# A change to a kernel

A Trainium2 kernel in raw Bass. Each change is traced through the code before it is run; then its result is given, and at the end why.

## The inputs

From the reference program:

~~~python
D_MODEL = 1024
BATCH = 1
SEQ = 2048
DEPTH = 1
N_GROUPS = 5
HEAD_DIM = 64
GROUP_HEADS = 4
GROUP_W = GROUP_HEADS * HEAD_DIM
MIX_W = N_GROUPS * GROUP_W
N_MEM = 256
CHUNK = 128
CONV_K = 4
RWKV_DECAY_RANK = 16
RWKV_A_RANK = 16
EPS = 1e-6
A_COLS = (GROUP_W, GROUP_W, GROUP_W)
B_COLS = (GROUP_W, GROUP_W, GROUP_W, GROUP_HEADS, GROUP_W)
C_COLS = (2 * GROUP_W, GROUP_W, GROUP_HEADS, GROUP_HEADS, GROUP_W, GROUP_W)
D_COLS = (GROUP_W, RWKV_DECAY_RANK, GROUP_W, GROUP_W, RWKV_A_RANK, GROUP_W)
M_COLS = (GROUP_W, GROUP_W)
GROUP_COLS = (sum(A_COLS), sum(B_COLS), sum(C_COLS), sum(D_COLS), sum(M_COLS))
D_W = sum(D_COLS)
IN_COLS = sum(GROUP_COLS)
CHUNK_2 = 64
Q_BLOCK = 128
A_HEADS = 4
A_HEAD_DIM = 128
A_WIDTH = A_HEADS * A_HEAD_DIM
A_KV_RANK = 128
IDX_HEADS = 8
IDX_DIM = 64
TOPK_MAX = 256
B_HEADS = 4
B_KEY_DIM = 128
B_VAL_DIM = 128
B_WIDTH = B_HEADS * B_VAL_DIM
B_FORGET = B_HEADS * B_KEY_DIM
D_MIX = A_WIDTH + B_WIDTH
REL_BUCKETS = 32
LN_EPS = 1e-5
def setup_inputs(seed=0):
    out = dict(first_inputs(seed))
    for name, value in second_inputs(seed + 1).items():
        if name != "x":
            out[name + "_2"] = value
    return out
def setup_inputs(seed=0):
    import zlib
    import numpy as np
    out = dict(_drawn_inputs(seed))
    spreads = {}
    factors = {'sgu_norm_g': 8.0,
     'sgu_b': 3.395,
     'fox_q_g': 8.0,
     'fox_k_g': 7.457,
     'mlstm_conv_b': 8.0,
     'mlstm_i_b': 200.0,
     'rwkv_w2': 6.671,
     'rwkv_a0': 6.269,
     'rwkv_k_k': 8.0,
     'rwkv_k_a': 2.684,
     'mem_norm_g': 8.0,
     'mem_q_g': 8.0,
     'mem_k_g': 8.0,
     'w_uk_2': 3.327,
     'w_uv_2': 2.875,
     'kv_norm_g_2': 8.0,
     'rel_bias_2': 8.0,
     'lb_logits_2': 4.684,
     'hgrn_norm_g_2': 17.855,
     'ln_b_2': 2.87}
    for name, (base, spread) in spreads.items():
        noise = np.random.default_rng([zlib.crc32(name.encode()), seed]).standard_normal(out[name].shape)
        drawn = base * np.exp(spread * noise) if base else spread * noise
        out[name] = jnp.asarray(drawn.astype(out[name].dtype))
    for name, factor in factors.items():
        out[name] = (out[name] * factor).astype(out[name].dtype)
    return out
~~~

## The kernel

This version passes the check below. Parts that the changes do not touch are left out, as marked.

~~~python
from contextlib import ExitStack, contextmanager
import numpy as np
import concourse.bass as bass
from concourse import mybir
F32 = mybir.dt.float32
F32R = mybir.dt.float32r
U32 = mybir.dt.uint32
I32 = mybir.dt.int32
U16 = mybir.dt.uint16
LN_EXP, TANH_EXP = "natural_log_exp_and_others", "exp_and_others"
SILU_TANH = "silu_and_others"
BF16 = mybir.dt.bfloat16
# ... lines 13 to 15 left out
P = 128
SEQ = 2048
TILES = SEQ // P
D_MODEL = 1024
KD = D_MODEL // P
# ... lines 21 to 39 left out
COLS2 = 3784
IDX_HEADS = 8
# ... lines 42 to 45 left out
PAD = 4
GROUP = 512
LEVELS = 7
BUCKETS = 32
TAB = 2560
NEAR = 512
def shape_constants():
    p = np.arange(P)[:, None]
    f = np.arange(P)[None, :]
    cols = [p == f, p <= f, p < f, p > f]
    for l in range(LEVELS):
        half = 1 << l
# ... lines 58 to 77 left out
def bucket_table():
    rel = np.arange(TAB) - (SEQ - 1)
    nb, max_dist = BUCKETS // 2, 256
# ... lines 81 to 88 left out
class Turns:
    HALF = 76
    def __init__(self, nc):
        self.sets = [[nc.alloc_semaphore(f"turn{a}_{n}") for n in range(self.HALF)] for a in range(2)]
# ... lines 93 to 96 left out
def step(nc, names):
    turns, names = nc.turns, names.split()
    own, before = turns.sets[turns.now], turns.ranges[1 - turns.now]
# ... lines 100 to 103 left out
        def _(sp):
            sp.sem_clear(before)
        yield block, type("Signals", (), dict(zip(names, own)))
        @block.gpsimd
        def _(pool):
            pool.drain()
class Buffers:
    def __init__(self, nc, ctx, phase):
        self._nc, self._ctx, self._phase = nc, ctx, phase
    def sb(self, name, shape, dt=F32):
        t = self._ctx.enter_context(self._nc.sbuf_tensor(f"{self._phase}_{name}", shape, dt))
        return t
    def ps(self, name, shape):
        t = self._ctx.enter_context(self._nc.psum_tensor(f"{self._phase}_{name}", shape, F32))
        return t
def together(engine, name, branches):
    at = []
    for n, branch in enumerate(branches):
        if name in branch:
            steps = branch[name](engine)
            place = next(steps, None)
            if place is not None:
                at.append([place, n, steps])
    while at:
        first = min(at, key=lambda b: (b[0], b[1]))
        place = next(first[2], None)
# ... lines 130 to 141 left out
def load(nc, name, pairs):
    with step(nc, "arrived") as (block, s):
        arrived = s.arrived
        @block.sync
        def _(sp):
            for dst, src in pairs:
                sp.dma_start(dst, src, allow_slow_non_contiguous=True).then_inc(arrived, 16)
            sp.wait_ge(arrived, 16 * len(pairs))
class Split:
# ... lines 151 to 182 stand in the diff
                for slot in range(4):
# ... lines 184 to 192 stand in the diff
                        for k in range(KD):
                            if t == 0:
                                pe.wait_ge(s.w_lo, KD * g + k + 1)
                            pe.matmul(sums, hT.hi[:, k, tile], wt.hi[:, k, 0:width], start=(k == 0), stop=False)
                            pe.matmul(sums, hT.hi[:, k, tile], wt.lo[:, k, 0:width], start=False, stop=False)
                            mm = pe.matmul(sums, hT.lo[:, k, tile], wt.hi[:, k, 0:width], start=False,
                                           stop=(k == KD - 1))
# ... lines 200 to 205 stand in the diff
                    eng.wait_ge(stored[m % 4], 16 * (m // 4))
                copy(stage[:, m % 4, 0:width], acc[:, m % 4, 0:width]).then_inc(copied[m % 2], 1)
# ... lines 208 to 221 stand in the diff
                for g, (n0, width) in enumerate(groups):
                    for k in range(KD):
# ... lines 224 to 232 stand in the diff
    pass
def spans(*ranges):
    return [(n, min(512, b - n)) for a, b in ranges for n in range(a, b, 512)]
UNITS = 6
REST = [[(0, 512)], [(512, 512)], [(1024, 512)], [(D_0, 512)], [(D_0 + 512, 512)], [(1536, 260), (D_0 + 1024, 32)]]
REST_STAGES = TILES * len(REST) // UNITS
REST_WEIGHTS = {0: 1, 1: 1, 3: 2, 4: 2, 6: 3, 7: 3, 8: 4, 9: 4, 11: 5, 12: 5}
REST_SIGNALS = "gt_in0 gt_in1 gt_in2 gw_in gw_hi gw_lo g_product ga_copied gd_copied g_stored0 g_stored1 "
def rest_buffers(B, w, hT, proj, big):
    b = Named()
    b.w_v, b.hT_d, b.proj, b.big = w.rearrange("(k p) n -> p k n", p=P), hT, proj, big
    b.raw = B.sb("graw", [P, KD // 2, 512])
    b.wt = [Split(B, f"gw{n}", [P, KD, 512]) for n in range(2)]
    b.hT = Split(B, "ghT", [P, 3, KD, P])
    b.stage = B.sb("gstage", [P, 2, 512])
# ... lines 248 to 250 left out
    for a, half in enumerate((b.hT.hi, b.hT.lo)):
        sp.dma_start(half[:, u % 3].bitcast(F32), b.hT_d[t, a]).then_inc(arrived, 16)
def rest_raw(b, sp, arrived, g, half):
    for k in range(KD // 2):
        at = 0
        for c0, width in REST[g]:
            sp.dma_start(b.raw[:, k, at:at + width], b.w_v[:, half * (KD // 2) + k, c0:c0 + width]).then_inc(arrived, 16)
            at += width
def rest_round(act, pool, b, g, half, hi, lo, arrived):
    wt, width = b.wt[g % 2], sum(wd for _, wd in REST[g])
    k0 = half * (KD // 2)
    if act:
        act.wait_ge(arrived, 16 * (KD // 2) * len(REST[g]))
        for k in range(KD // 2):
            act.activation(wt.hi[:, k0 + k, 0:width], b.raw[:, k, 0:width], ACT.Copy).then_inc(hi, 1)
    if pool:
        for k in range(KD // 2):
            pool.wait_ge(hi, k + 1)
            pool.tensor_tensor(wt.lo[:, k0 + k, 0:width], b.raw[:, k, 0:width], wt.hi[:, k0 + k, 0:width].bitcast(F32),
                               ALU.subtract).then_inc(lo, 1)
def stages_setup(nc, mb, qb, b, w, proj):
    with step(nc, "arrived w_in0 w_in1 w_hi pool_lo dve_lo t_in cleared") as (block, s):
        KH, wt = KD // 2, b.wt[0]
        w_in = (s.w_in0, s.w_in1)
        def lo(eng, n, done):
            eng.wait_ge(s.w_hi, n + 1)
            eng.tensor_tensor(wt.lo[:, n], b.raw[:, n % KH], wt.hi[:, n].bitcast(F32), ALU.subtract).then_inc(done, 1)
# ... lines 278 to 291 left out
        def _(act):
            act.preload_act_table_set(LN_EXP)
            for n in range(KD):
                if n % KH == 0:
                    act.wait_ge(w_in[n // KH], 16 * KH)
                act.activation(wt.hi[:, n], b.raw[:, n % KH], ACT.Copy).then_inc(s.w_hi, 1)
        @block.vector
        def _(dve):
            dve.memset(mb.state[:], 0.0).then_inc(s.cleared, 1)
            dve.memset(mb.m_prev[:], 0.0).then_inc(s.cleared, 1)
            dve.memset(mb.vx[:, :, :, HD:], 1.0).then_inc(s.cleared, 1)
            for n in range(1, KD, 2):
                lo(dve, n, s.dve_lo)
            dve.wait_ge(s.cleared, 3)
            dve.wait_ge(s.dve_lo, KH)
        @block.gpsimd
        def _(pool):
            for n in range(0, KD, 2):
                lo(pool, n, s.pool_lo)
            pool.wait_ge(s.pool_lo, KH)
def rest_products(b, s, stage):
# ... lines 313 to 316 left out
    half = int(REST_WEIGHTS.get(stage - 1) == g_next)
    at = lambda j, part: 0.005 + 0.97 * (j + part) / UNITS
    stored = (s.g_stored0, s.g_stored1)
    gt_in = (s.gt_in0, s.gt_in1, s.gt_in2)
    def sync(sp):
# ... lines 322 to 325 left out
        for j in range(UNITS):
# ... lines 327 to 333 left out
            n0 = 0
# ... lines 335 to 345 left out
    def tensor(pe):
        for j, u in enumerate(units):
            g = u // TILES
            wt, sums = b.wt[g % 2], b.big[:, 6 + j % 2, 0:sum(wd for _, wd in REST[g])]
# ... lines 350 to 362 left out
        width = sum(wd for _, wd in REST[u // TILES])
# ... lines 364 to 389 left out
    c.ident, c.upto, c.before, c.after, c.ones = (t[:, k] for k in (IDENT, UPTO, BEFORE, AFTER, ONES))
    return c
def tokens(ap, i, n, c0, c1, pad=0):
# ... lines 393 to 410 left out
    b.tp = B.ps("gtp", [P, HEADS, P])
# ... lines 412 to 421 left out
def sgu(c, B, s, proj, mixed, i):
# ... lines 423 to 443 left out
    def vector(dve):
# ... lines 445 to 458 left out
        for h in range(HEADS):
            cols = slice(h * HD, (h + 1) * HD)
# ... lines 461 to 480 left out
def memory_buffers(B, kv):
    MT = N_MEM // P
# ... lines 483 to 494 left out
PLACES = [0, 512, 1024, 1288]
MT = N_MEM // P
def first_projection(nc, c, w, consts, proj, spilled, kv):
    NT = MT + TILES
    with ExitStack() as ctx:
        B = Buffers(nc, ctx, "fp")
        ws = Split(B, "ws", [P, KD, PLACES[3] + 512])
        raw = B.sb("raw", [P, 4, 512])
        hT = Split(B, "hT", [P, 3, KD, P])
        xt = B.sb("xt", [P, 3, D_MODEL])
# ... lines 505 to 508 left out
        stage = B.sb("stage", [P, 4, 512])
# ... lines 510 to 513 left out
        acc = B.ps("acc", [P, 4, 512])
        tp = B.ps("tp", [P, 2, KD // 2, P])
# ... lines 516 to 519 left out
        with step(nc, "const_in eps_set gains_in zeroed zero_out x_in0 x_in1 x_in2 rs normed turned copied rounded rest "
# ... lines 521 to 523 left out
            x_in, spilt = (s.x_in0, s.x_in1, s.x_in2), (s.spilt0, s.spilt1, s.spilt2)
            w_in, stored = (s.w_in0, s.w_in1, s.w_in2, s.w_in3), (s.stored0, s.stored1, s.stored2, s.stored3)
            w_lo, copied = (s.pool_lo, s.dve_lo), (s.act_copied, s.dve_copied)
# ... lines 527 to 531 left out
            def _(sp):
                def rows(j):
                    if j >= 3:
                        sp.wait_ge(s.turned, 2 * (j - 2))
                    src = w['mem'][j * P:(j + 1) * P, :] if j < MT else w['x'][(j - MT) * P:(j - MT + 1) * P, :]
                    sp.dma_start(xt[:, j % 3], src).then_inc(x_in[j % 3], 16)
                def weights(n):
                    _, src, c0, width, j = slices[n]
                    if n >= 4:
                        sp.wait_ge(w_lo[n % 2], (n - 4) // 2 + 1)
                    sp.dma_start(raw[:, n % 4, 0:width], src[j * P:(j + 1) * P, c0:c0 + width]).then_inc(w_in[n % 4], 16)
# ... lines 543 to 584 left out
            def _(act):
# ... lines 586 to 595 left out
                def slice_hi(n):
                    place, _, _, width, j = slices[n]
# ... lines 598 to 813 left out
def fox_rwkv_and_gating(nc, c, w, proj, mixed):
    A = HD + 1
    with ExitStack() as ctx:
        B = Buffers(nc, ctx, "fox")
# ... lines 818 to 826 left out
        with ExitStack() as early:
            E = Buffers(nc, early, "foxq")
# ... lines 829 to 832 left out
                def _(sp):
                    g = sgu_setup_loads(ub, sp, s.sgu_in, w)
                    for dst, src in ((gq[:, 0], w['fox_q_g']), (gq[:, 1], w['fox_k_g']), (bf[:], w['fox_f_b'])):
                        sp.dma_start(dst, row(src)).then_inc(s.gains_in, 16)
                    n = fox_prepare_loads(pb, sp, s.ahead_in, proj, 0) + sgu_loads(ub, sp, s.ahead_in, proj, 0)
                    sp.wait_ge(s.sgu_in, g)
                    sp.wait_ge(s.gains_in, 48)
                    sp.wait_ge(s.ahead_in, n)
                @block.tensor
                def _(pe):
                    pe.wait_ge(s.sgu_in, 48)
                    for h in range(HEADS):
                        t = pe.transpose(ub.tp[:, h], ub.wt[:, h], c.ident)
                    t.then_inc(s.turned, 1)
                @block.vector
                def _(dve):
                    dve.memset(carry[:], 0.0).then_inc(s.cleared, 1)
                    dve.wait_ge(s.gains_in, 48)
                    dve.tensor_scalar(gq[:, 0], gq[:, 0], HD ** -0.5, None, ALU.mult).then_inc(s.scaled, 1)
                    dve.wait_ge(s.turned, 1)
                    dve.tensor_tensor(ub.wT[:], ub.tp[:], spread(c.upto, 1, HEADS), ALU.mult).then_inc(s.masked, 1)
# ... lines 854 to 859 left out
                    def _(sp):
                        together(sp, "sync", branches)
                    @block.scalar
                    def _(act):
                        together(act, "scalar", branches)
                    @block.vector
                    def _(dve):
                        together(dve, "vector", branches)
                    @block.tensor
                    def _(pe):
                        together(pe, "tensor", branches)
# ... lines 871 to 901 left out
                def _(act):
                    together(act, "scalar", branches)
                @block.vector
                def _(dve):
                    together(dve, "vector", branches)
                @block.tensor
                def _(pe):
                    together(pe, "tensor", branches)
# ... lines 910 to 940 left out
        n, before = turns[key]
# ... lines 942 to 962 left out
    def keep(act, h):
        for p, (x, wd) in enumerate(PIECES):
            n = h * NP + p
            yield at_turn(h, p) + 0.3 * pitch
            act.wait_ge(s.f_turned, n + 1)
            if n >= 2:
                act.wait_ge(s.f_weighed, n - 1)
            act.activation(pT[:, n % 2, 0:wd // P],
                           big[:, turns["T", h, p][0], 0:wd].rearrange("p (b t) -> p b t", t=P), ACT.Copy)\
               .then_inc(s.f_kept, 1)
# ... lines 973 to 1018 left out
    def turn(pe, h, p):
        x, wd = PIECES[p]
        n = take(pe, "T", h, p)
        for t in range(wd // P):
            m = pe.transpose(big[:, n, t * P:(t + 1) * P], L[:, h % 2, x + t * P:x + (t + 1) * P], c.ident)
        m.then_inc(s.f_turned, 1)
# ... lines 1025 to 1044 left out
    b.tp = E.ps("tp", [P, 2, HEADS, P])
# ... lines 1046 to 1055 left out
    aug, sq, ss, cum, tot, tp, carry, qT, kT, gq, fb = (b.aug, b.sq, b.ss, b.cum, b.tot, b.tp, b.carry, b.qT, b.kT,
                                                        b.gq, b.fb)
# ... lines 1058 to 1078 left out
        x2 = x.rearrange("p u a h d -> p u (a h d)")
# ... lines 1080 to 1151 left out
    b.nb = B.sb("nb", [P, HEADS])
    b.M = B.sb("M", [HEADS, P])
    b.nM = B.sb("nM", [HEADS, P])
    b.rows = B.sb("rows", [HEADS, 3, P])
# ... lines 1156 to 1169 left out
    for dst, src in pairs:
# ... lines 1171 to 1180 left out
    nb, cw = b.nb, b.cw
# ... lines 1182 to 1271 left out
    M, nM, rows, tok, cd, E, kw, inter, num, sq, ss = (b.M, b.nM, b.rows, b.tok, b.cd, b.E, b.kw, b.inter, b.num,
                                                       b.sq, b.ss)
# ... lines 1274 to 1398 left out
def memory_chunk(c, b, s, proj, t0, parity, more):
    MT = N_MEM // P
# ... lines 1401 to 1403 left out
    place = lambda h: 2 * (h % 2) + h // 2
    tq = big[:, 5, 0:2 * P].rearrange("p (j t) -> p j t", j=2)
    sc = big[:, 4:6].rearrange("p b (j t) -> p (b j) t", j=2)
    tp = big[:, 4:6].rearrange("p b (j m t) -> p (b j) m t", j=2, m=MT)
# ... lines 1408 to 1486 left out
def memory_and_mlstm(nc, c, w, proj, mixed, hT, kv):
    with ExitStack() as ctx:
        B = Buffers(nc, ctx, "mm")
# ... lines 1490 to 1495 left out
        def store(sp, s, t0, parity):
            sp.dma_start(mixed[bass.ds(t0, P), 2 * GW:3 * GW], mb.h[:, parity].rearrange("p h d -> p (h d)"))\
              .then_inc(s.stored, 16)
            sp.dma_start(mixed[bass.ds(t0, P), 4 * GW:5 * GW], qb.qz[:, parity, 0:GW]).then_inc(s.stored, 16)
            sp.wait_ge(s.stored, 32)
        def stage(t):
            t0, parity, front, back, more, before = t * P, t % 2, t + 1 < TILES, t >= 0, t + 2 < TILES, t >= 1
            rest = t + 1 < REST_STAGES
# ... lines 1504 to 1515 left out
                def _(sp):
                    if before:
                        store(sp, s, t0 - P, 1 - parity)
                    together(sp, "sync", branches)
                @block.gpsimd
                def _(pool):
                    together(pool, "gpsimd", branches)
                @block.scalar
                def _(act):
                    together(act, "scalar", branches)
                @block.vector
                def _(dve):
                    together(dve, "vector", branches)
                @block.tensor
                def _(pe):
                    together(pe, "tensor", branches)
# ... lines 1532 to 1535 left out
            def _(sp):
                store(sp, s, SEQ - P, 1)
# ... lines 1538 to 1557 left out
        for dst, src in pairs:
# ... lines 1559 to 1577 left out
    b.kn = B.sb("kn", [P, GW])
# ... lines 1579 to 1595 left out
def rwkv_front(c, B, s, proj, i):
# ... lines 1597 to 1601 left out
    loT, wa, kk, kn, sq, ss, ex, X, Pm = B.loT, B.wa, B.kk, B.kn, B.sq, B.ss, B.ex, B.X, B.Pm
# ... lines 1603 to 1648 left out
    def vector(dve):
# ... lines 1650 to 1695 left out
        for h in range(HEADS):
            yield (26 + 2 * h) / N
            dve.wait_ge(s.grams, h + 1)
            ps = B.big[:, h % 2].rearrange("p (b a t) -> p b a t", b=2, a=2)
# ... lines 1700 to 1791 left out
def rwkv_back(c, B, s, i):
# ... lines 1793 to 1800 left out
    def scalar(act):
# ... lines 1802 to 1810 left out
        act.activation(y.rearrange("p (j r) d -> p j r d", j=2), pairs(both), ACT.Copy).then_inc(s.ry_kept, 1)
# ... lines 1812 to 1846 left out
    def tensor(pe):
        yield 1 / N
        pe.wait_ge(s.s0_done, 1)
        for j in range(2):
            cols = slice(j * HD, (j + 1) * HD)
# ... lines 1852 to 1865 left out
        for j in range(2):
            cols = slice(j * HD, (j + 1) * HD)
# ... lines 1868 to 1870 left out
            for r in range(2):
                h = 2 * j + r
                pe.matmul(both[:, r, cols], G[:, 0, h, 0], U[:, h], start=False, stop=False)
                m = pe.matmul(both[:, r, cols], G[:, 1, h, 0], v[:, h], start=False, stop=True)
        m.then_inc(s.ry_ps, 1)
        yield 18 / N
        pe.wait_ge(s.ry_kept, 1)
        for j in range(2):
            dst = both[:, 0, j * P:(j + 1) * P]
            pe.matmul(dst, tl[:, 2, j * P:(j + 1) * P],
                      U[:, 2 * j:2 * j + 2].rearrange("p h d -> p (h d)"), start=True, stop=False)
            m = pe.matmul(dst, tl[:, 3, j * P:(j + 1) * P], x[:, D_V + j * P:D_V + (j + 1) * P],
                          start=False, stop=True)
# ... lines 1884 to 1902 stand in the diff
        if ln:
            gb = B.sb("gb", [P, 2, D_MODEL])
# ... lines 1905 to 2052 stand in the diff
                    xu = xt.rearrange("p (n c) -> p n c", n=2)
                    if not ln:
                        dve.tensor_tensor(xu, xu, acc[:, u % 2], ALU.add)
                        dve.drain().then_inc(s.added, 1)
                        dve.drain().then_inc(s.summed, 1)
                        continue
                    for n in range(2):
                        dve.scalar_tensor_tensor(out=xu[:, n], in0=xu[:, n], scalar=ALPHA, in1=acc[:, u % 2, n],
                                                 op0=ALU.mult, op1=ALU.add)
                    dve.drain().then_inc(s.added, 1)
                    for n in range(2):
                        dve.bn_stats(st[:, n], xu[:, n])
                    dve.drain()
                    dve.bn_aggr(ag[:], st[:].rearrange("p a b -> p (a b)"))
                    dve.drain().then_inc(s.vars, 1)
                    dve.wait_ge(s.rs, u + 1)
                    dve.tensor_scalar(xt, xt, ag[:, 0:1], ag[:, 1:2], ALU.subtract, ALU.mult)
                    dve.drain()
                    if u == 0:
                        dve.wait_ge(s.par_in, 32)
# ... lines 2073 to 2087 stand in the diff
HGRN_SIGNALS = ("hx_in hf_ahead sigs h_tanhs h_silus f_done logf turned_hq hq_kept turned_hk hk_kept sums b_kept pairs own_set "
                "diffs h_exps tilde picked e_in e_out ee_done ke_t ktok_done ho_ps up_ps sqd rs hy_done ")
BIAS_SIGNALS = "bias_in flipped flip_kept "
def bias_load(bias, s, table):
    def sync(sp):
        yield 0.003
        sp.dma_start(bias[:], bass.AP(tensor=table.tensor, offset=SEQ - NEAR, ap=[[1, P], [TAB, HEADS], [1, NEAR]]))\
          .then_inc(s.bias_in, 16)
# ... lines 2096 to 2123 left out
def index_scores(c, b, s, proj, big, k):
    W = (k + 1) * P
    iq, iw, iqT, rel, score = b.iq[:, k % 2], b.iw[:, k % 2], b.iqT, b.rel, b.score[:, k % 3]
    PIECES = [(x, min(512, W - x)) for x in range(0, W, 512)]
    NP = len(PIECES)
    TURNS = [(2 * j + r, x, wd) for j in range(IDX_HEADS // 2) for x, wd in PIECES for r in range(2)]
    first = 0.06
    place = lambda n: first + (0.96 - first) * n / (IDX_HEADS * NP + 1)
# ... lines 2132 to 2137 left out
    def vector(dve):
# ... lines 2139 to 2146 left out
        for n, (h, x, wd) in enumerate(TURNS):
# ... lines 2148 to 2157 left out
            d.then_inc(s.summed, 1)
# ... lines 2159 to 2161 left out
    def scalar(act):
        yield 0.04
        act.wait_ge(s.iq_turned, 1)
        act.activation(iqT[:].rearrange("p a t -> p (a t)"), big[:, 0], ACT.Copy).then_inc(s.iq_kept, 1)
# ... lines 2166 to 2190 left out
    b.hi = B.sb("hi", [P, SEQ], U16)
    b.lo = B.sb("lo", [P, 2, SEQ], U16)
# ... lines 2193 to 2195 left out
    b.kept = B.sb("kept", [P, 2, 3])
    b.counts = B.sb("counts", [P, 16])
    b.sums = B.sb("sums", [P, 16])
# ... lines 2199 to 2204 left out
        def _(dve):
            dve.memset(b.at[:, 2:3], -32767.5).then_inc(s.start_set, 1)
SELECT_SIGNALS = "low_found "
def upper_half(c, b, s, k):
    W = (k + 1) * P
    score = b.score[:, k % 3, 0:W]
    hi, lo, counts = b.hi[:, 0:W], b.lo[:, k % 2, 0:W], b.counts
# ... lines 2212 to 2251 left out
def lower_half(c, b, s, k):
    W = (k + 1) * P
    score, sel = b.score[:, k % 3, 0:W], b.sel[:, k % 2, 0:W]
    lo, signs, eq = b.lo[:, k % 2, 0:W], b.signs[:, 0:W], b.eq[:, 0:W]
# ... lines 2256 to 2258 left out
    sums, at, way = b.sums, b.at, b.way
# ... lines 2260 to 2329 left out
def attend(c, b, s, proj, big, k):
    H, R = 4, P
    W = (k + 1) * P
# ... lines 2333 to 2337 left out
    NP = len(PIECES)
# ... lines 2339 to 2356 left out
        n, before = turns[key if len(key) > 1 else key[0]]
# ... lines 2358 to 2397 left out
    def keep(act, h):
        for p, (x, wd) in enumerate(PIECES):
            n = h * NP + p
            yield at_turn(h, p) + 0.4 * pitch
            act.wait_ge(s.turned, n + 1)
            if n >= 2:
                act.wait_ge(s.weighed, n - 1)
            act.activation(pT[:, n % 2, 0:wd // P],
                           big[:, bank("T", h, p), 0:wd].rearrange("p (b t) -> p b t", t=P), ACT.Copy)\
               .then_inc(s.kept, 1)
# ... lines 2408 to 2477 left out
    def turn(pe, h, p):
        x, wd = PIECES[p]
        n = take(pe, "T", h, p)
        for t in range(wd // P):
            m = pe.transpose(big[:, n, t * P:(t + 1) * P], b.L[:, h % 2, x + t * P:x + (t + 1) * P], c.ident)
        m.then_inc(s.turned, 1)
# ... lines 2484 to 2538 left out
        def _(act):
            act.wait_ge(s.diffd, 1)
            act.activation(lb[:], lb[:], ACT.Exp).then_inc(s.expd, 1)
# ... lines 2542 to 2557 left out
        half = 1 << l
# ... lines 2559 to 2733 left out
def second_mixers(nc, c, w, proj, mix, table, onehot):
    H, R, KEEP = 4, 128, float(TOPK)
    with ExitStack() as ctx:
        B = Buffers(nc, ctx, "ds")
# ... lines 2738 to 2744 left out
        with ExitStack() as early:
            E = Buffers(nc, early, "dp")
# ... lines 2747 to 2777 left out
                def _(act):
                    act.wait_ge(s.squares, 1)
                    rstd(act, c, ss[:], R).then_inc(s.rs, 1)
# ... lines 2781 to 2795 left out
                def _(sp):
                    sp.wait_ge(s.bias_kept, 1)
                    sp.dma_start(table, tb[:]).then_inc(s.table_out, 16)
                    sp.wait_ge(s.table_out, 16)
# ... lines 2800 to 2809 left out
            def _(sp):
                n = index_loads(ib, sp, s.arrived, proj, TILES - 1) + attend_loads(ab, sp, s.arrived, proj, TILES - 1)
                n += hgrn_loads(hb, sp, s.arrived, proj, 0)
                sp.wait_ge(s.arrived, n)
        order = list(range(TILES - 1, -1, -1))
        for k in range(TILES + 4):
# ... lines 2816 to 2824 left out
            with step(nc, names) as (block, s):
# ... lines 2826 to 2840 left out
                def _(sp):
                    stores = 0
                    if k >= 4:
                        t = order[k - 4]
                        sp.dma_start(mix[t * P:(t + 1) * P, 0:512], ab.q[:, t % 2]).then_inc(s.stored, 16)
                        stores += 1
                    if 1 <= k <= TILES:
                        t = k - 1
                        sp.dma_start(mix[t * P:(t + 1) * P, 512:1024], hb.y[:, t % 2].rearrange("p h d -> p (h d)"))\
                          .then_inc(s.stored, 16)
                        stores += 1
                    if stores:
                        sp.wait_ge(s.stored, 16 * stores)
                    together(sp, "sync", branches)
                @block.gpsimd
                def _(pool):
                    together(pool, "gpsimd", branches)
                @block.scalar
                def _(act):
                    together(act, "scalar", branches)
                @block.vector
                def _(dve):
                    together(dve, "vector", branches)
                @block.tensor
                def _(pe):
                    together(pe, "tensor", branches)
def program(nc, t, consts, onehot, out):
    w = {n: (v[0] if v.shape[0] == 1 else v) for n, v in t.items()}
    out = out[0]
    def scratch(name, shape):
        return nc.dram_tensor(name, shape, F32, kind="Internal").ap()
    proj1, mixed1 = scratch("proj1", [SEQ + PAD, COLS1]), scratch("mixed1", [SEQ, MIX1])
    x2 = scratch("x2", [SEQ, D_MODEL])
    proj2, mixed2 = scratch("proj2", [SEQ, COLS2]), scratch("mixed2", [SEQ, D_MODEL])
    table = scratch("table", [HEADS, TAB])
    turned = nc.dram_tensor("turned", [TILES, 2, P, KD, P], F32, kind="Internal").ap()
    nc.turns = Turns(nc)
    with ExitStack() as ctx:
        c = constant_buffers(nc, ctx)
        with ExitStack() as own:
            kv = memory_values(Buffers(nc, own, "kv"))
            first_projection(nc, c, w, consts, proj1, turned, kv)
# ... lines 2883 to 2891 stand in the diff
INPUTS = """x mem norm_g w_in w_out sgu_norm_g sgu_w sgu_b fox_q_g fox_k_g fox_f_b mlstm_conv_w mlstm_conv_b
mlstm_i_b mlstm_f_b mlstm_out_g rwkv_mu rwkv_w0 rwkv_w2 rwkv_a0 rwkv_a2 rwkv_k_k rwkv_k_a rwkv_r_k rwkv_ln_g
mem_norm_g mem_w_kv mem_q_g mem_k_g w_in_2 w_uk_2 w_uv_2 kv_norm_g_2 rel_bias_2 lb_logits_2 hgrn_norm_g_2 w_o_2
ln_g_2 ln_b_2""".split()
def kernel(**inputs):
    import concourse.bacc as bacc
    from concourse.bass_utils import run_bass_kernel_spmd
    nc = bacc.Bacc("TRN2", target_bir_lowering=False, num_devices=1)
# ... lines 2900 to 2912 left out
~~~

## The check

Each version is built for the chip and then run in the instruction-level simulator with its race detector on. The run must end, and the outputs must be finite and agree with the reference within bounds. A version can fail by a data race, a semaphore race, a deadlock, NaN or inf, wrong values, a read of memory that it has not written, or a refusal by the build. The simulator fills memory that was never written with NaN and refuses most reads of bytes that still belong to an earlier tile.

## Change 1, to the kernel above

~~~diff
--- before.py
+++ after.py
@@ -151,32 +151,43 @@
     def __init__(self, B, name, shape):
         self.hi = B.sb(f"{name}_hi", shape, F32R)
         self.lo = B.sb(f"{name}_lo", shape, F32R)
-def gemm(nc, c, hT, w, out, groups, name, pad):
+def second_projection(nc, c, x, w, out, groups, raw):
     w_v = w.rearrange("(k p) n -> p k n", p=P)
     with ExitStack() as ctx:
-        B = Buffers(nc, ctx, name)
-        raw = B.sb("w", [P, KD, 512])
+        B = Buffers(nc, ctx, "g2")
+        hT = Split(B, "hT", [P, KD, SEQ])
+        xt = B.sb("xt", [P, 3, D_MODEL // 2])
+        tp = B.ps("tp", [P, 2, KD // 2, P])
         wt = Split(B, "ws", [P, KD, 512])
         stage = B.sb("stage", [P, 4, 512])
         acc = B.ps("acc", [P, 4, 512])
-        with step(nc, "w_in w_hi w_lo w_free product act_copied dve_copied stored0 stored1 stored2 stored3") \
+        with step(nc, "w_in w_hi w_lo w_free product act_copied dve_copied stored0 stored1 stored2 stored3 "
+                      "x_in0 x_in1 x_in2 turned x_hi x_lo") \
                 as (block, s):
             stored = (s.stored0, s.stored1, s.stored2, s.stored3)
-            copied = (s.act_copied, s.dve_copied)
+            copied, x_in = (s.act_copied, s.dve_copied), (s.x_in0, s.x_in1, s.x_in2)
             @block.sync
             def _(sp):
                 def weights(g):
                     n0, width = groups[g]
                     for k in range(KD):
-                        if g:
-                            sp.wait_ge(s.w_lo, KD * (g - 1) + k + 1)
+                        sp.wait_ge(s.w_lo, KD * (g - 1) + k + 1)
                         sp.dma_start(raw[:, k, 0:width], w_v[:, k, n0:n0 + width]).then_inc(s.w_in, 16)
-                weights(0)
+                def half_rows(v):
+                    t, c0 = v // 2, v % 2 * 512
+                    if v >= 3:
+                        sp.wait_ge(s.turned, v - 2)
+                    sp.dma_start(xt[:, v % 3], x[t * P:(t + 1) * P, c0:c0 + 512]).then_inc(x_in[v % 3], 16)
+                for v in range(5):
+                    half_rows(v)
                 for g, (n0, width) in enumerate(groups):
                     for t in range(TILES):
                         m = g * TILES + t
+                        if g == 0:
+                            for v in range(2 * t + 5, min(2 * t + 7, 2 * TILES)):
+                                half_rows(v)
                         sp.wait_ge(copied[m % 2], m // 2 + 1)
-                        sp.dma_start(out[pad + t * P:pad + (t + 1) * P, n0:n0 + width], stage[:, m % 4, 0:width])\
+                        sp.dma_start(out[t * P:(t + 1) * P, n0:n0 + width], stage[:, m % 4, 0:width])\
                           .then_inc(stored[m % 4], 16)
                         if t == 1 and g + 1 < len(groups):
                             weights(g + 1)
@@ -184,9 +195,23 @@
                     sp.wait_ge(stored[slot], 16 * TILES * len(groups) // 4)
             @block.tensor
             def _(pe):
+                def turn(t):
+                    for half in range(2):
+                        v = 2 * t + half
+                        pe.wait_ge(x_in[v % 3], 16 * (v // 3 + 1))
+                        if t:
+                            pe.wait_ge(s.x_lo, 2 * (t - 1) + half + 1)
+                        for k in range(4):
+                            m = pe.transpose(tp[:, half, k], xt[:, v % 3, k * P:(k + 1) * P], c.ident)
+                        m.then_inc(s.turned, 1)
+                turn(0)
                 for g, (n0, width) in enumerate(groups):
                     for t in range(TILES):
                         m = g * TILES + t
+                        if g == 0 and t + 1 < TILES:
+                            turn(t + 1)
+                        if g == 0:
+                            pe.wait_ge(s.x_lo, 2 * (t + 1))
                         if m >= 4:
                             pe.wait_ge(copied[m % 2], (m - 4) // 2 + 1)
                         tile, sums = slice(t * P, (t + 1) * P), acc[:, m % 4, 0:width]
@@ -200,6 +225,17 @@
                             if t == TILES - 1 and k < KD - 1:
                                 mm.then_inc(s.w_free, 1)
                         mm.then_inc(s.product, 1)
+            def tile_hi(act, t):
+                for half in range(2):
+                    act.wait_ge(s.turned, 2 * t + half + 1)
+                    act.activation(hT.hi[:, 4 * half:4 * half + 4, t * P:(t + 1) * P], tp[:, half], ACT.Copy)\
+                       .then_inc(s.x_hi, 1)
+            def tile_lo(dve, t):
+                for half in range(2):
+                    place = (slice(None), slice(4 * half, 4 * half + 4), slice(t * P, (t + 1) * P))
+                    dve.wait_ge(s.x_hi, 2 * t + half + 1)
+                    dve.tensor_tensor(hT.lo[place], tp[:, half], hT.hi[place].bitcast(F32), ALU.subtract)\
+                       .then_inc(s.x_lo, 1)
             def copy_out(eng, copy, m, width):
                 eng.wait_ge(s.product, m + 1)
                 if m >= 4:
@@ -208,14 +244,19 @@
             @block.scalar
             def _(act):
                 for g, (n0, width) in enumerate(groups):
-                    act.wait_ge(s.w_in, 16 * KD * (g + 1))
+                    if g:
+                        act.wait_ge(s.w_in, 16 * KD * g)
                     for k in range(KD):
                         if g and k < KD - 1:
                             act.wait_ge(s.w_free, (KD - 1) * (g - 1) + k + 1)
                         elif g:
                             act.wait_ge(s.product, TILES * g)
                         act.activation(wt.hi[:, k, 0:width], raw[:, k, 0:width], ACT.Copy).then_inc(s.w_hi, 1)
+                        if g == 0 and k in (4, 7):
+                            tile_hi(act, (k - 4) // 3)
                     for t in range(0, TILES, 2):
+                        for u in (t + 2, t + 3) if g == 0 and t + 3 < TILES else ():
+                            tile_hi(act, u)
                         copy_out(act, lambda o, i: act.activation(o, i, ACT.Copy), g * TILES + t, width)
             @block.vector
             def _(dve):
@@ -224,9 +265,16 @@
                         dve.wait_ge(s.w_hi, KD * g + k + 1)
                         dve.tensor_tensor(wt.lo[:, k, 0:width], raw[:, k, 0:width],
                                           wt.hi[:, k, 0:width].bitcast(F32), ALU.subtract).then_inc(s.w_lo, 1)
+                        if g == 0 and k in (4, 7):
+                            tile_lo(dve, (k - 4) // 3)
+                    if g == 0:
+                        tile_lo(dve, 2)
                     if g:
                         copy_out(dve, dve.tensor_copy, g * TILES - 1, groups[g - 1][1])
                     for t in range(1, TILES - 1, 2):
+                        for u in (t + 2, t + 3) if g == 0 else ():
+                            if u < TILES:
+                                tile_lo(dve, u)
                         copy_out(dve, dve.tensor_copy, g * TILES + t, width)
                 copy_out(dve, dve.tensor_copy, TILES * len(groups) - 1, groups[-1][1])
 class Named:
@@ -1884,19 +1932,18 @@
         m.then_inc(s.st_ps, 1)
     return {"scalar": scalar, "vector": vector, "tensor": tensor}
 ALPHA = 2.0 ** 0.25
-def project_out(nc, c, mix, w_out, x_old, x_out, name, turned_out=None, ln=None):
+def project_out(nc, c, mix, w_out, x_old, x_out, name, ln=None, ahead=()):
     K = mix.shape[1] // P
     KB = [(k, min(4, K - k)) for k in range(0, K, 4)]
     nb = len(KB)
+    def passed(u, b):
+        return 2 * b + u + 1 if u < 2 else (nb - 1) * u + b + 1
     with ExitStack() as ctx:
         B = Buffers(nc, ctx, name)
-        wo = B.sb("wo", [P, K if not ln else 2, D_MODEL])
-        if ln:
-            ws = Split(B, "ws", [P, K, D_MODEL])
-            mS = Split(B, "mS", [P, K, P])
-        m = B.sb("m", [P, K * P])
         x = B.sb("x", [P, 3, D_MODEL])
-        mT = mS.hi if ln else B.sb("mT", [P, K, P])
+        ws = Split(B, "ws", [P, K, D_MODEL])
+        mS = Split(B, "mS", [P, 2, K, P])
+        m = B.sb("m", [P, 2, K * P])
         tp = B.ps("tp", [P, nb, 4, P])
         acc = B.ps("acc", [P, 2, 2, 512])
         loads = []
@@ -1905,148 +1952,131 @@
             st = B.sb("st", [P, 2, 6])
             ag = B.sb("ag", [P, 2])
             loads += [(gb[:, 0], row(ln[0])), (gb[:, 1], row(ln[1]))]
-        else:
-            tq = B.ps("tq", [P, 4, P])
-        with step(nc, "w_in0 w_in1 w_in2 par_in m_in x_in0 x_in1 x_in2 turned kept passed prod added summed vars rs "
-                      "stored0 stored1 stored2 x_turned x_hi x_lo w_hi w_lo kept_lo wa_in wb_in") as (block, s):
+        with step(nc, "w_in0 w_in1 w_in2 w_hi w_lo par_in ahead_in m_in0 m_in1 x_in0 x_in1 x_in2 turned kept kept_lo "
+                      "passed prod added summed vars rs stored0 stored1 stored2") as (block, s):
             x_in, stored = (s.x_in0, s.x_in1, s.x_in2), (s.stored0, s.stored1, s.stored2)
-            w_in = (s.w_in0, s.w_in1, s.w_in2)
-            w_v = w_out.rearrange("(k p) n -> p k n", p=P)
+            w_in, m_in = (s.w_in0, s.w_in1, s.w_in2), (s.m_in0, s.m_in1)
             @block.sync
             def _(sp):
+                def columns(u):
+                    if u >= 2:
+                        sp.wait_ge(s.turned, nb * (u - 1))
+                    sp.dma_start(m[:, u % 2], mix[u * P:(u + 1) * P, :]).then_inc(m_in[u % 2], 16)
+                def rows(u):
+                    if u >= 3:
+                        sp.wait_ge(stored[u % 3], 16 * (u // 3))
+                    sp.dma_start(x[:, u % 3], x_old[u * P:(u + 1) * P, :]).then_inc(x_in[u % 3], 16)
                 def store(u):
                     sp.wait_ge(s.summed, u + 1)
                     sp.dma_start(x_out[u * P:(u + 1) * P, :], x[:, u % 3]).then_inc(stored[u % 3], 16)
+                columns(0)
+                for k in range(K):
+                    if k >= 3:
+                        sp.wait_ge(s.w_lo, k - 2)
+                    sp.dma_start(x[:, k % 3], w_out[k * P:(k + 1) * P, :]).then_inc(w_in[k % 3], 16)
+                    if k == 0:
+                        columns(1)
+                sp.wait_ge(s.w_lo, K)
+                rows(0)
+                rows(1)
+                columns(2)
+                rows(2)
+                for dst, src in loads:
+                    sp.dma_start(dst, src).then_inc(s.par_in, 16)
                 for u in range(TILES):
-                    if u:
-                        sp.wait_ge(s.turned, nb * u)
-                    sp.dma_start(m[:], mix[u * P:(u + 1) * P, :]).then_inc(s.m_in, 16)
-                    if u == 0:
-                        for k in range(0 if ln else K):
-                            sp.dma_start(wo[:, k], w_v[:, k]).then_inc(w_in[k // 4], 16)
-                        for k in range(K if ln else 0):
-                            if k >= 2:
-                                sp.wait_ge(s.w_lo, k - 1)
-                            sp.dma_start(wo[:, k % 2], w_v[:, k]).then_inc((s.wa_in, s.wb_in)[k % 2], 16)
-                    if u >= 3:
-                        store(u - 3)
-                        sp.wait_ge(stored[u % 3], 16 * (u // 3))
-                        if not ln:
-                            sp.wait_ge(s.x_turned, 2 * (u - 2))
-                    sp.dma_start(x[:, u % 3], x_old[u * P:(u + 1) * P, :]).then_inc(x_in[u % 3], 16)
-                    if u == 1:
-                        for dst, src in loads:
-                            sp.dma_start(dst, src).then_inc(s.par_in, 16)
-                for u in range(TILES - 3, TILES):
+                    if u + 3 < TILES:
+                        columns(u + 3)
                     store(u)
+                    if u + 3 < TILES:
+                        rows(u + 3)
+                    if u == 4:
+                        for dst, src in ahead:
+                            sp.dma_start(dst, src).then_inc(s.ahead_in, 16)
                 for slot in range(3):
                     sp.wait_ge(stored[slot], 16 * len(range(slot, TILES, 3)))
+                if ahead:
+                    sp.wait_ge(s.ahead_in, 16 * len(ahead))
             @block.tensor
             def _(pe):
                 def turn(u):
-                    pe.wait_ge(s.m_in, 16 * (u + 1))
+                    pe.wait_ge(m_in[u % 2], 16 * (u // 2 + 1))
                     for b, (k0, kn) in enumerate(KB):
                         if u:
-                            pe.wait_ge(s.kept_lo if ln else s.kept, nb * (u - 1) + b + 1)
+                            pe.wait_ge(s.kept_lo, nb * (u - 1) + b + 1)
                         for k in range(kn):
-                            t = pe.transpose(tp[:, b, k], m[:, (k0 + k) * P:(k0 + k + 1) * P], c.ident)
+                            t = pe.transpose(tp[:, b, k], m[:, u % 2, (k0 + k) * P:(k0 + k + 1) * P], c.ident)
                         t.then_inc(s.turned, 1)
-                def multiply(u, b):
-                    k0, kn = KB[b]
-                    pe.wait_ge(s.kept_lo if ln else s.kept, nb * u + b + 1)
-                    if u == 0 and not ln:
-                        pe.wait_ge(w_in[b], 16 * kn)
-                    if u >= 2 and b == 0:
-                        pe.wait_ge(s.added, u - 1)
+                def products(u, k):
+                    for n in range(2):
+                        cols, sums = slice(n * 512, (n + 1) * 512), acc[:, u % 2, n]
+                        pe.matmul(sums, mS.hi[:, u % 2, k], ws.hi[:, k, cols], start=(k == 0), stop=False)
+                        pe.matmul(sums, mS.hi[:, u % 2, k], ws.lo[:, k, cols], start=False, stop=False)
+                        t = pe.matmul(sums, mS.lo[:, u % 2, k], ws.hi[:, k, cols], start=False, stop=(k == K - 1))
+                    return t
+                turn(0)
+                turn(1)
+                for b, (k0, kn) in enumerate(KB):
+                    if b == nb - 1:
+                        turn(2)
+                    pe.wait_ge(s.kept_lo, nb + b + 1)
                     for k in range(k0, k0 + kn):
-                        if ln and u == 0:
-                            pe.wait_ge(s.w_lo, k + 1)
-                        for n in range(2 if ln else 0):
-                            cols, sums = slice(n * 512, (n + 1) * 512), acc[:, u % 2, n]
-                            pe.matmul(sums, mS.hi[:, k], ws.hi[:, k, cols], start=(k == 0), stop=False)
-                            pe.matmul(sums, mS.hi[:, k], ws.lo[:, k, cols], start=False, stop=False)
-                            t = pe.matmul(sums, mS.lo[:, k], ws.hi[:, k, cols], start=False, stop=(k == K - 1))
-                        for n in range(0 if ln else 2):
-                            t = pe.matmul(acc[:, u % 2, n], mT[:, k], wo[:, k, n * 512:(n + 1) * 512],
-                                          start=(k == 0), stop=(k == K - 1))
-                    t.then_inc(s.passed if b < nb - 1 else s.prod, 1)
-                def turn_x(u, half):
-                    pe.wait_ge(s.summed, u + 1)
-                    if 2 * u + half:
-                        pe.wait_ge(s.x_lo, 2 * u + half)
-                    for k in range(4):
-                        t = pe.transpose(tq[:, k], x[:, u % 3, (4 * half + k) * P:(4 * half + k + 1) * P], c.ident)
-                    t.then_inc(s.x_turned, 1)
-                turn(0)
-                for u in range(TILES):
+                        pe.wait_ge(s.w_lo, k + 1)
+                        for u in range(2):
+                            t = products(u, k)
+                            if k == k0 + kn - 1:
+                                t.then_inc(s.passed if b < nb - 1 else s.prod, 1)
+                for u in range(2, TILES):
                     if u + 1 < TILES:
                         turn(u + 1)
-                    for b in range(nb):
-                        multiply(u, b)
-                        if not ln and u and b < 2:
-                            turn_x(u - 1, b)
-                if not ln:
-                    turn_x(TILES - 1, 0)
-                    turn_x(TILES - 1, 1)
+                    pe.wait_ge(s.added, u - 1)
+                    for b, (k0, kn) in enumerate(KB):
+                        pe.wait_ge(s.kept_lo, nb * u + b + 1)
+                        for k in range(k0, k0 + kn):
+                            t = products(u, k)
+                        t.then_inc(s.passed if b < nb - 1 else s.prod, 1)
             @block.scalar
             def _(act):
-                def keep(u, b):
-                    act.wait_ge(s.turned, nb * u + b + 1)
-                    if u and b < nb - 1:
-                        act.wait_ge(s.passed, (nb - 1) * (u - 1) + b + 1)
-                    elif u:
-                        act.wait_ge(s.prod, u)
-                    k0, kn = KB[b]
-                    act.activation(mT[:, k0:k0 + kn], tp[:, b, 0:kn], ACT.Copy).then_inc(s.kept, 1)
-                def round_x(u, half):
-                    act.wait_ge(s.x_turned, 2 * u + half + 1)
-                    act.activation(turned_out.hi[:, 4 * half:4 * half + 4, u * P:(u + 1) * P], tq[:], ACT.Copy)\
-                       .then_inc(s.x_hi, 1)
+                def keep(u):
+                    for b, (k0, kn) in enumerate(KB):
+                        act.wait_ge(s.turned, nb * u + b + 1)
+                        if u >= 2 and b < nb - 1:
+                            act.wait_ge(s.passed, passed(u - 2, b))
+                        elif u >= 2:
+                            act.wait_ge(s.prod, u - 1)
+                        act.activation(mS.hi[:, u % 2, k0:k0 + kn], tp[:, b, 0:kn], ACT.Copy).then_inc(s.kept, 1)
                 if ln:
                     act.preload_act_table_set(LN_EXP)
-                for b in range(nb):
-                    keep(0, b)
-                for k in range(K if ln else 0):
-                    act.wait_ge((s.wa_in, s.wb_in)[k % 2], 16 * (k // 2 + 1))
-                    act.activation(ws.hi[:, k], wo[:, k % 2], ACT.Copy).then_inc(s.w_hi, 1)
+                keep(0)
+                for k in range(K):
+                    act.wait_ge(w_in[k % 3], 16 * (k // 3 + 1))
+                    act.activation(ws.hi[:, k], x[:, k % 3], ACT.Copy).then_inc(s.w_hi, 1)
+                    if k == 0:
+                        keep(1)
                 for u in range(TILES):
-                    for b in range(nb):
-                        if u + 1 < TILES:
-                            keep(u + 1, b)
-                        if not ln and u and b < 2:
-                            round_x(u - 1, b)
+                    if u + 2 < TILES:
+                        keep(u + 2)
                     if ln:
                         act.wait_ge(s.vars, u + 1)
                         act.activation(ag[:, 1:2], ag[:, 1:2], ACT.Ln, bias=c.eps[:, 1:2])
                         act.drain()
                         act.activation(ag[:, 1:2], ag[:, 1:2], ACT.Exp, scale=-0.5).then_inc(s.rs, 1)
-                if not ln:
-                    round_x(TILES - 1, 0)
-                    round_x(TILES - 1, 1)
             @block.vector
             def _(dve):
-                def rest_x(u):
-                    for half in range(2):
-                        place = (slice(None), slice(4 * half, 4 * half + 4), slice(u * P, (u + 1) * P))
-                        dve.wait_ge(s.x_hi, 2 * u + half + 1)
-                        dve.tensor_tensor(turned_out.lo[place], tq[:], turned_out.hi[place].bitcast(F32),
-                                          ALU.subtract).then_inc(s.x_lo, 1)
-                def rest_m(u, b):
-                    dve.wait_ge(s.kept, nb * u + b + 1)
-                    if u and b < nb - 1:
-                        dve.wait_ge(s.passed, (nb - 1) * (u - 1) + b + 1)
-                    elif u:
-                        dve.wait_ge(s.prod, u)
-                    k0, kn = KB[b]
-                    dve.tensor_tensor(mS.lo[:, k0:k0 + kn], tp[:, b, 0:kn], mS.hi[:, k0:k0 + kn].bitcast(F32),
-                                      ALU.subtract).then_inc(s.kept_lo, 1)
-                for b in range(nb if ln else 0):
-                    rest_m(0, b)
+                def rest(u):
+                    for b, (k0, kn) in enumerate(KB):
+                        dve.wait_ge(s.kept, nb * u + b + 1)
+                        dve.tensor_tensor(mS.lo[:, u % 2, k0:k0 + kn], tp[:, b, 0:kn],
+                                          mS.hi[:, u % 2, k0:k0 + kn].bitcast(F32), ALU.subtract).then_inc(s.kept_lo, 1)
+                rest(0)
+                for k in range(K):
+                    dve.wait_ge(s.w_hi, k + 1)
+                    dve.tensor_tensor(ws.lo[:, k], x[:, k % 3], ws.hi[:, k].bitcast(F32), ALU.subtract)\
+                       .then_inc(s.w_lo, 1)
+                    if k == 0:
+                        rest(1)
                 for u in range(TILES):
-                    for b in range(nb if ln and u + 1 < TILES else 0):
-                        rest_m(u + 1, b)
-                    if not ln and u:
-                        rest_x(u - 1)
+                    if u + 2 < TILES:
+                        rest(u + 2)
                     dve.wait_ge(x_in[u % 3], 16 * (u // 3 + 1))
                     dve.wait_ge(s.prod, u + 1)
                     xt = x[:, u % 3]
@@ -2073,15 +2103,6 @@
                     dve.tensor_tensor(xt, xt, gb[:, 0], ALU.mult)
                     dve.drain()
                     dve.tensor_tensor(xt, xt, gb[:, 1], ALU.add).then_inc(s.summed, 1)
-                if not ln:
-                    rest_x(TILES - 1)
-            if ln:
-                @block.gpsimd
-                def _(pool):
-                    for k in range(K):
-                        pool.wait_ge(s.w_hi, k + 1)
-                        pool.tensor_tensor(ws.lo[:, k], wo[:, k % 2], ws.hi[:, k].bitcast(F32), ALU.subtract)\
-                            .then_inc(s.w_lo, 1)
 INDEX_SIGNALS = "iq_ahead iq_scaled iq_turned iq_kept dots relus summed "
 ATTEND_SIGNALS = ("q_ahead g_in silus q_turned q_kept ql_ps ql_kept biased logits added maxed exps turned kept weighed "
                   "o_kept o_ps y_done ")
@@ -2883,9 +2904,10 @@
             memory_and_mlstm(nc, c, w, proj1, mixed1, turned, kv)
         fox_rwkv_and_gating(nc, c, w, proj1, mixed1)
         with ExitStack() as own:
-            hT = Split(Buffers(nc, own, "second"), "hT", [P, KD, SEQ])
-            project_out(nc, c, mixed1, w['w_out'], w['x'], x2, "po", turned_out=hT)
-            gemm(nc, c, hT, w['w_in_2'], proj2, spans((0, COLS2)), "g2", 0)
+            raw, w_v = Buffers(nc, own, "second").sb("raw", [P, KD, 512]), w['w_in_2'].rearrange("(k p) n -> p k n", p=P)
+            project_out(nc, c, mixed1, w['w_out'], w['x'], x2, "po",
+                        ahead=[(raw[:, k], w_v[:, k, 0:512]) for k in range(KD)])
+            second_projection(nc, c, x2, w['w_in_2'], proj2, spans((0, COLS2)), raw)
         second_mixers(nc, c, w, proj2, mixed2, table, onehot)
         project_out(nc, c, mixed2, w['w_o_2'], x2, out, "pf", ln=(w['ln_g_2'], w['ln_b_2']))
     nc.sync.sem_clear(nc.turns.ranges[1 - nc.turns.now])
~~~

### Trace

1. The hunks in order.
 - `gemm` becomes `second_projection`. It now owns hT, a three-slot xt of half rows (2 KiB each), tp (2 banks), wt, stage and acc (4 banks), with new semaphores x_in0 to x_in2, turned, x_hi and x_lo. The caller passes raw in.
 - SP gains `half_rows`. Five are issued up front, then two per tile inside group 0.
 - PE gains `turn(t)`, called one tile ahead, and a wait on x_lo.
 - ACT gains `tile_hi` and DVE gains `tile_lo`, after k 4 and 7 and inside the copy-out loops.
 - `project_out` uses the hi/lo split in both uses, double-buffers m and mS, stages weights through x, and loads `ahead`.
 - GpSimd's share and the transposes of x2 in `project_out` are removed.
 - `program` allocates raw and passes the loads of group 0's weights as `ahead`.

2. Space. In `second_projection`, hT is 128 KiB, xt 6, wt 32, stage 8 and raw 16, which makes 190 KiB. The old first call of `project_out` held hT 128, wo 40, m 5, x 12 and mT 5, also 190 KiB. The peak is unchanged. The new "po" holds raw 16, x 12, ws 80, mS 20 and m 10, or 138 KiB. PSUM is 3+4 banks in "po" (nb = 3 for K = 10) and 2+4 in "g2", under 8.

3. Does `project_out` start up without a cycle? SP issues columns(0), weight row 0, columns(1) and rows 1 and 2. Row 3 waits `w_lo >= 1`. ACT runs keep(0), which needs turned 1 to 3 from turn(0), then w_hi 1, then keep(1). DVE runs rest(0), w_lo 1, rest(1). PE's turn(1) needs kept_lo 1 to 3, given by rest(0). The weight rounding needs nothing further from PE, so w_lo reaches 10 and SP goes on to rows(0), rows(1) and columns(2), the last needing turned 3. PE's turn(2) at b = 2 needs m_in0 = 32, which columns(2) gives. It progresses.

4. Are the counts of `passed` right? The first pair increments in the order b=0: u=0, u=1; b=1: u=0, u=1. That gives 1, 2, 3, 4, and `2 * b + u + 1` names the same values. For u = 2 the increments are 5 and 6, and `(nb - 1) * u + b + 1` gives 5 and 6. keep(2) therefore overwrites slot 0 of mS only after its reader. DVE's `rest` lacks its own wait on passed, but it waits on `kept`, which ACT raises only after that wait.

5. Middle trip and end of `project_out`: at SP u = 2, columns(5) needs turned 12. turn(3) supplies it at the start of PE's u = 2, before `added`. At u = 12 columns(15) needs turned 42, from turn(13) at PE's u = 12. Each engine's steps ahead are supplied. x's slots are reused for rows only after `sp.wait_ge(s.w_lo, K)`, and each w_lo follows ACT's read through w_hi. The stores and ahead loads are all awaited at the end, so x2 and raw are complete before the next step.

6. PSUM in "g2": tp half 0 is read by ACT, then by DVE after x_hi, and rewritten by PE only after `pe.wait_ge(s.x_lo, 2 * (t - 1) + half + 1)`. The Trainium skill's PSUM page says two engines on one bank and quadrant collide; these waits keep the three apart.

7. Start of `second_projection`. SP: v = 0, 1, 2 go out at once; v = 3 waits turned 1 and v = 4 waits turned 2. PE's turn(0) uses v = 0 and 1 and waits on no x_lo, so turned becomes 2 and SP issues 3 and 4. ACT rounds k = 0 to 4 from raw (already loaded), then runs tile_hi(0), then k = 5 to 7, then tile_hi(1). DVE mirrors it. PE's turn(1) uses v = 2 and 3 and needs x_lo 1 and 2, from tile_lo(0); turned becomes 4. tile_hi(1) needs 3 and 4, so it runs.

8. SP then enters g = 0, t = 0. `range(2 * t + 5, min(2 * t + 7, 2 * TILES))` is 5 and 6. v = 5 waits turned 3 and v = 6 waits turned 4; both are met. Next SP reaches `sp.wait_ge(copied[m % 2], m // 2 + 1)` with m = 0, that is act_copied >= 1. Is this copy reachable with v = 0 to 6 loaded?

9. ACT at t = 0: `for u in (t + 2, t + 3)` gives 2 and 3, both before `copy_out(act, ..., 0)`. tile_hi(2) needs turned 5 and 6. PE reaches turn(2) at its t = 1, after tile 0's products, which need x_lo 2 and w_lo 8. turn(2) reads v = 4 (x_in1 >= 32) and v = 5 (x_in2 >= 32), and x_lo 3 and 4 come from tile_lo(1). It runs, so tile_hi(2) runs. DVE's tile_lo(2) follows before its copy loop.

10. tile_hi(3) needs turned 7, then `2 * 3 + 1 + 1` = 8. PE's t = 2 calls turn(3): half 0 is v = 6, x_in0 >= 48, met by v = 0, 3, 6. Half 1 is v = 7, x_in1 >= 16 * (7 // 3 + 1) = 48. Slot 1 has received v = 1 and 4 only, so x_in1 stands at 32.

11. Who issues v = 7? Only SP's t = 1 trip, `range(7, 9)`, after the t = 0 wait on act_copied. Only ACT's `copy_out` of m = 0 raises that, since `copied[m % 2]` with even m is ACT's and DVE copies odd m. ACT stands in tile_hi(3) before it. The cycle is: SP waits for ACT's copy, ACT waits for turned 8, PE waits for x_in1 = 48, which waits for SP.

12. Could another line break it? PE executes its stream in order and tile 1's products change nothing for ACT. DVE's tile_lo(3) also waits for x_hi 7 and 8, and DVE gives no copy for m = 0, since it copies odd m. The prefetch loop issues exactly five, and no other `half_rows` call exists. The full "g2" step is printed for these engines, so no unseen line intervenes.

13. Forecast: `project_out` runs through, with its reuse of x and mS ordered by w_lo, passed and kept. The second projection then stops at its first tile on every schedule, with SP, ACT and PE waiting on one another. No earlier race or missing write was found. The expected failure is a deadlock.

Verdict before the run: it deadlocks (chance of passing: 3 in 100).

### Result

The version deadlocked.

~~~text
DeadlockException: Deadlock detected!
simulate(): machine quiescent with 28 timeline(s) still parked — deadlock:
  core 0 I-23287: parked on SemWait { wait: SyncWait { sync_type: semaphore, id: 105, ant_name: Some("turn0_5"), wait_mode: sem_ge_imm, wait_value: Some(1), wait_reg: None }, receive_overhead_ns: 0 }
  core 0 I-23809: parked on SemWait { wait: SyncWait { sync_type: semaphore, id: 112, ant_name: Some("turn0_12"), wait_mode: sem_ge_imm, wait_value: Some(48), wait_reg: None }, receive_overhead_ns: 12 }
  core 0 I-27201: parked on SemWait { wait: SyncWait { sync_type: semaphore, id: 114, ant_name: Some("turn0_14"), wait_mode: sem_ge_imm, wait_value: Some(8), wait_reg: None }, receive_overhead_ns: 8 }
  core 0 I-27592: parked on SemWait { wait: SyncWait { sync_type: semaphore, id: 115, ant_name: Some("turn0_15"), wait_mode: sem_ge_imm, wait_value: Some(8), wait_reg: None }, receive_overhead_ns: 7 }
[cut]
~~~

## Trying a fix

Steps 10 and 11 found it: SP parks on act_copied (turn0_5) at 1, PE on x_in1 (turn0_12) at 48, ACT on turned (turn0_14) at 8; DVE follows on x_hi (turn0_15) at 8. A repair must issue v = 2t + 7 before the copied wait.

~~~diff
--- before.py
+++ after.py
@@ -179,5 +179,5 @@
                         sp.wait_ge(s.turned, v - 2)
                     sp.dma_start(xt[:, v % 3], x[t * P:(t + 1) * P, c0:c0 + 512]).then_inc(x_in[v % 3], 16)
-                for v in range(5):
+                for v in range(6):
                     half_rows(v)
                 for g, (n0, width) in enumerate(groups):
@@ -185,5 +185,5 @@
                         m = g * TILES + t
                         if g == 0:
-                            for v in range(2 * t + 5, min(2 * t + 7, 2 * TILES)):
+                            for v in range(2 * t + 6, min(2 * t + 8, 2 * TILES)):
                                 half_rows(v)
                         sp.wait_ge(copied[m % 2], m // 2 + 1)
~~~

Before waiting for copy t, SP has now issued v up to 2t + 7, the last half that tile t + 3 needs. Its new wait there is turned 2t + 5, which `turn(t + 2)` gives after products needing only copies up to t - 4. Slots stay guarded by turned, all 32 halves go out once, and space is unchanged. The risk is a second fault in group 0 or the changed final `project_out`, which the stop hid; recounting found none. Chance of passing: 90 in 100.

The patched version passed the check.

The patched version passed in the simulator and was not run on a chip. The patch cures the cycle, for DVE's odd copies too, and gives up no part of the change; in group 0 each store of tiles 0 to 12 now queues behind one more load. "A repair must issue v = 2t + 7" is too strong: ACT and DVE could copy before rounding tile t + 3. The products need copies only to t - 4, but `turn(t + 2)` reaches t - 3 through x_lo.

## Why change 1 failed

The rule comes from the code: on an in-order engine, an increment that a wait depends on cannot come from work queued behind that wait. Before the change hT was complete when `gemm` began, and `weights(0)` preceded the first copy wait, so no load behind that wait was needed for the copy. A chip would hang too (not run): the Trainium skill names unsatisfiable semaphore waits as a cause of hangs.

The trace in hindsight. The forecast was right; steps 9 to 11 decided it. Step 12 is false where it says "no other `half_rows` call exists": a second call stands in the group 0 loop, the one that step 11 uses for v = 7. The conclusion survives, since that call is blocked. The failing run settles that `project_out` does not stop the program earlier, and the patched version shows that the later steps pass the check as well.

To carry over. When a change interleaves prefetch loads with copy-out waits on one in-order queue, count the loads issued before the first such wait against all that the awaited engine consumes before its first copy, its work ahead included.
